# A change to a kernel

A Trainium2 kernel in raw Bass for eight cores. Each change is traced through the code before it is run; then its result is given, and at the end why.

## The inputs

From the reference program:

~~~python
D_MODEL = 1024
BATCH = 8
SEQ = 4096
DEPTH = 2
DEC_BATCH = 8
DEC_SEQ = 64
PAST_LEN = 1024
Q_BLOCK = 128
FOX_HEADS = 8
FOX_HEAD_DIM = 64
FOX_DIM = FOX_HEADS * FOX_HEAD_DIM
CONV_DIM = 512
CONV_WIDTH = 3
GMLP_CHUNK = 128
GMLP_GROUPS = 8
GMLP_DIM = D_MODEL
GMLP_GROUP_DIM = GMLP_DIM // GMLP_GROUPS
MEM_LEN = 256
MEM_HEADS = 4
MEM_HEAD_DIM = 128
MEM_DIM = MEM_HEADS * MEM_HEAD_DIM
D_FF = ((8 * D_MODEL + 3 * 256 - 1) // (3 * 256)) * 256
N_EVEN = (DEPTH + 1) // 2
N_ODD = DEPTH // 2
DEEPNORM_ALPHA = (2 * DEPTH) ** 0.25
DEEPNORM_BETA = (8 * DEPTH) ** -0.25
LN_EPS = 1e-5
EVEN_SPLITS = (FOX_DIM, 2 * FOX_DIM, 3 * FOX_DIM, 3 * FOX_DIM + FOX_HEADS,
               3 * FOX_DIM + FOX_HEADS + CONV_DIM, 3 * FOX_DIM + FOX_HEADS + 2 * CONV_DIM)
EVEN_IN_DIM = 3 * FOX_DIM + FOX_HEADS + 3 * CONV_DIM
def setup_inputs(seed: int = 0) -> dict:
    key = jax.random.key(seed)
    ks = iter(jax.random.split(key, 40))
    nrm = lambda shape, s=1.0: jax.random.normal(next(ks), shape, jnp.float32) * s
    d = D_MODEL
    return {
        'x_prompt': nrm((BATCH, SEQ, d)),
        'x_sample': nrm((DEC_BATCH, DEC_SEQ, d)),
        'cache_fox_k': nrm((N_EVEN, DEC_BATCH, PAST_LEN, FOX_HEADS, FOX_HEAD_DIM)),
        'cache_fox_v': nrm((N_EVEN, DEC_BATCH, PAST_LEN, FOX_HEADS, FOX_HEAD_DIM)),
        'cache_fox_logf': jax.nn.log_sigmoid(nrm((N_EVEN, DEC_BATCH, PAST_LEN, FOX_HEADS)) + 2.5),
        'state_conv': nrm((N_EVEN, DEC_BATCH, CONV_WIDTH - 1, CONV_DIM), 0.5),
        'cache_mem_k': nrm((DEPTH, DEC_BATCH, MEM_LEN, MEM_HEADS, MEM_HEAD_DIM)),
        'cache_mem_v': nrm((DEPTH, DEC_BATCH, MEM_LEN, MEM_HEADS, MEM_HEAD_DIM)),
        'mem_prompt': nrm((BATCH, MEM_LEN, d)),
        'w_in_even': nrm((N_EVEN, d, EVEN_IN_DIM), d ** -0.5),
        'b_forget': jax.random.uniform(next(ks), (N_EVEN, FOX_HEADS), jnp.float32, 1.0, 4.0),
        'conv_w': nrm((N_EVEN, CONV_WIDTH, CONV_DIM), CONV_WIDTH ** -0.5),
        'w_out_even': nrm((N_EVEN, FOX_DIM + CONV_DIM, d), (FOX_DIM + CONV_DIM) ** -0.5 * DEEPNORM_BETA),
        'w_in_odd': nrm((N_ODD, d, 2 * GMLP_DIM), d ** -0.5),
        'b_in_odd': nrm((N_ODD, 2 * GMLP_DIM), 0.02),
        'gmlp_norm_g': 1.0 + nrm((N_ODD, GMLP_DIM), 0.02),
        'gmlp_norm_b': nrm((N_ODD, GMLP_DIM), 0.02),
        'gmlp_w_s': nrm((N_ODD, GMLP_GROUPS, GMLP_CHUNK, GMLP_CHUNK), GMLP_CHUNK ** -0.5),
        'gmlp_b_s': 1.0 + nrm((N_ODD, GMLP_GROUPS, GMLP_CHUNK), 0.02),
        'w_out_odd': nrm((N_ODD, GMLP_DIM, d), GMLP_DIM ** -0.5 * DEEPNORM_BETA),
        'mem_w_q': nrm((DEPTH, d, MEM_DIM), d ** -0.5),
        'mem_w_k': nrm((DEPTH, d, MEM_DIM), d ** -0.5),
        'mem_w_v': nrm((DEPTH, d, MEM_DIM), d ** -0.5),
        'mem_w_o': nrm((DEPTH, MEM_DIM, d), MEM_DIM ** -0.5 * DEEPNORM_BETA),
        'ffn_w_gate': nrm((DEPTH, d, D_FF), d ** -0.5),
        'ffn_w_up': nrm((DEPTH, d, D_FF), d ** -0.5),
        'ffn_w_down': nrm((DEPTH, D_FF, d), D_FF ** -0.5 * DEEPNORM_BETA),
        'ln_g': 1.0 + nrm((DEPTH, 3, d), 0.02),
        'ln_b': nrm((DEPTH, 3, d), 0.02),
    }
~~~

## The kernel

This version passes the check below. Parts that the changes do not touch are left out, as marked.

~~~python
import contextlib
from dataclasses import dataclass
import numpy as np
import concourse.bass as bass
import concourse.mybir as mybir
from concourse.bass_utils import run_bass_kernel_spmd
F32 = mybir.dt.float32
BF16 = mybir.dt.bfloat16
AF = mybir.ActivationFunctionType
ALU = mybir.AluOpType
NTILE = 8
SMP = 8
ALPHA = float((2 * 2) ** 0.25)
EPS = 1e-5
MSC = float(128 ** -0.5)
TOK = 4160
WSPEC = {
    'win0': (1024, 3080), 'wout0': (1024, 1024), 'win1': (1024, 2048), 'wout1': (1024, 1024),
}
for _l in range(2):
    WSPEC[f'mq{_l}'] = (1024, 512); WSPEC[f'mk{_l}'] = (1024, 512); WSPEC[f'mv{_l}'] = (1024, 512)
    WSPEC[f'mo{_l}'] = (512, 1024)
    WSPEC[f'fg{_l}'] = (1024, 2816); WSPEC[f'fu{_l}'] = (1024, 2816); WSPEC[f'fd{_l}'] = (2816, 1024)
BIG = 210944
class Counts:
    def __init__(self, known):
        self.known = known
        self.at = {}
        self.n = {}
        self.bank = {}
    def mark(self, sem, key, by):
        self.n[sem] = self.n.get(sem, 0) + by
        self.at[sem, key] = self.n[sem]
        return by
class Lane:
    def __init__(self, e, name, sems, counts):
        self.e = e
        self.name = name
        self.sems = sems
        self.counts = counts
        self.seen = {}
    def wait_ge(self, sem, key):
        if not self.counts.known:
            return
        v = self.counts.known[sem, key]
        if v > self.seen.get(sem, 0):
            self.seen[sem] = v
            self.e.wait_ge(self.sems[sem], v)
    def done(self, key):
        return self.sems[self.name], self.counts.mark(self.name, key, 1)
    def landed(self, sem, key):
        return self.sems[sem], self.counts.mark(sem, key, 16)
# ... lines 53 to 62 left out
ORDER = [0, SMP, 1, 2, 3, 4, 5, 6, 7]
TAG = {t: ORDER.index(t) for t in ORDER}
def cols_of(t):
    return (4096, 64) if t == SMP else (t * 512, 512)
FFN_TILES = [(i * 384, 384) for i in range(10)] + [(3840, 320)]
XSEQ = [(t, s) for t in ORDER for s in range(1 if t == SMP else 4)]
XIDX = {k: i for i, k in enumerate(XSEQ)}
XSLOT = {k: i % 2 for i, k in enumerate(XSEQ)}
STGSEQ = [(p, t, s) for t in ORDER for p in ('kt', 'vt') for s in range(1 if t == SMP else 4)]
STGIDX = {k: i for i, k in enumerate(STGSEQ)}
PIECES = [(4096, 64, SMP)] + [(t * 512 + j * 256, 256, t) for t in range(NTILE) for j in range(2)]
def piece_stages(u):
    out = [(('lx', u), -0.60)]
    for m in range(4):
        out += [(('wo', u, m, q), 0.02 + 0.13 * m + 0.03 * q) for q in range(4)]
    out += [(('st', u, 0), 0.62), (('sub', u, 0, 0), 0.64), (('rs', u, 0), 0.66), (('sub', u, 0, 1), 0.66), (('mul', u, 0, 0), 0.72),
            (('mul', u, 0, 1), 0.75), (('aff', u, 0, 0), 0.78), (('xb', u, 0), 0.79), (('aff', u, 0, 1), 0.82), (('xb', u, 1), 0.83)]
    for m in range(2):
        out += [(('mq', u, m, q), 1.0 + 0.07 * m + 0.015 * q) for q in range(4)]
    for h in range(4):
        out += [(('sm', u, h), 1.17 + 0.12 * h), (('om', u, h), 1.23 + 0.12 * h)]
    for m in range(4):
        out += [(('mo', u, m, q), 1.67 + 0.05 * m + 0.02 * q) for q in range(2)]
    out += [(('st', u, 1), 1.92), (('sub', u, 1, 0), 1.94), (('rs', u, 1), 1.96), (('sub', u, 1, 1), 1.96), (('mul', u, 1, 0), 2.02),
            (('mul', u, 1, 1), 2.05), (('aff', u, 1, 0), 2.08), (('aff', u, 1, 1), 2.11), (('sp', u), 2.13)]
    return out
def attention_order():
    steps = [(t, c, b) for t in range(NTILE) for c in range(4) for b in range(4 * t + 4)]
    n = len(steps)
    turn = (n - 18) / 16.5
    begin = [18 + turn * u for u in range(15)] + [n, n + 0.62 * turn]
    for u, (_, _, t) in enumerate(PIECES):
        assert t == SMP or u >= 15 or begin[u] >= 8 * (t + 1) * (t + 2) + 7
    places = {}
    for u in range(len(PIECES)):
        for k, (stage, at) in enumerate(piece_stages(u)):
            places.setdefault(max(18 if u < 3 else 0, int(begin[u] + at * turn)), []).append((begin[u] + at * turn, u, k, stage))
    for u, (_, _, t) in enumerate(PIECES[1:15], 1):
        at = max(begin[u] - 0.5 * turn, 8 * (t + 1) * (t + 2) + 4)
        places.setdefault(int(at), []).append((at, u, 0, ('lc', u)))
    out = [('bias', 0), ('aug', 0, 0), ('aug', 0, 1), ('aug', 0, 2), ('aug', 0, 3)]
    out += [('qt', 0, c) for c in range(4)]
    for g, (t, c, b) in enumerate(steps):
        if b == 0 and c == 0 and t == 1:
            out += [('mem', 'T', 0)] + [('mem', p, l) for l in range(2) for p in ('k', 'v')] + [('mem', 's', 0)]
        if b == 0 and c == 1 and t + 1 < NTILE:
            out.append(('bias', t + 1))
        if b == 0 and c > 0 and t + 1 < NTILE:
            out += [('qt', t + 1, c - 1), ('aug', t + 1, c - 1)]
        if b == 0 and c == 0 and t > 0:
            out += [('qt', t, 3), ('aug', t, 3)]
        out.append(('S', g))
        out += [p[3] for p in sorted(places.pop(g, []))]
        if g >= 2:
            out.append(('PV', g - 2))
            if steps[g - 2][1] == 3 and steps[g - 2][2] == 4 * steps[g - 2][0] + 3:
                out.append(('cs', steps[g - 2][0]))
    out += [('PV', n - 2), ('PV', n - 1), ('cs', 7), ('lc', 15), ('lc', 16), ('free',)]
    for g in sorted(places):
        out += [p[3] for p in sorted(places[g])]
    return steps, out
STEPS, ATT = attention_order()
def ffn_order(l):
    out = []
    n = len(FFN_TILES)
    def norm_of(i):
        at = {3: [('st', i)], 4: [('sub', i, 0)], 5: [('rs', i), ('sub', i, 1)], 6: [('mul', i, 0)], 7: [('mul', i, 1)]}
        for c in range(8):
            at.setdefault(7 + c, []).append(('aff', i, c))
        if l == 0:
            at[15] = [('sp', i)]
        else:
            for s in range(3):
                at[16 + 2 * s] = [('y', i, s)]
        return at
    for i in range(n):
        out.append(('ld', i))
        at = norm_of(i - 1) if i > 0 else {}
        for f in range(22):
            out.append(('gu', i, f))
            out += at.get(f, [])
        if i == n - 1:
            out.append(('free',))
        for m in range(8):
            out.append(('dn', i, m))
    for f, stages in sorted(norm_of(n - 1).items()):
        out += stages
    return out
def gmlp_order():
# ... lines 152 to 154 left out
    for i in range(last + 1):
# ... lines 156 to 158 left out
        if t is None:
            out.append(('free', 1))
        else:
            out.append(('ld', t))
        for s in range(4):
            if s < nsub:
                out.append(('v', t, s))
            if q is not None:
                if s < 2:
                    out.append(('mul', q, 1, s))
                out += [('aff', q, 1, 2 * s), ('aff', q, 1, 2 * s + 1)]
        if q is not None:
            out.append(('sp', q))
        if t is not None:
            out.append(('lx', t))
        if p is not None:
            out.append(('st', p, 0))
        for c in range(8):
            if t is not None:
                out.append(('u', t, c))
            if c == 0 and t is not None:
                out.append(('vs', t))
            if c == 1:
                if p is not None:
                    out += [('sub', p, 0, 0), ('rs', p, 0), ('sub', p, 0, 1)]
                if t is not None:
                    out.append(('vr', t))
            if c == 3 and p is not None:
                out.append(('mul', p, 0, 0))
# ... lines 188 to 211 left out
GMLP = gmlp_order()
FFN = [ffn_order(0), ffn_order(1)]
def build_once(known):
    nc = bass.Bass("TRN2", target_bir_lowering=False)
    din = lambda name, shape: nc.dram_tensor(name, list(shape), F32, kind="ExternalInput").ap()
    dout = lambda name, shape: nc.dram_tensor(name, list(shape), F32, kind="ExternalOutput").ap()
# ... lines 218 to 232 left out
    hid = lambda name, shape, dt: nc.dram_tensor(name, list(shape), dt, kind="Internal").ap()
    XD = [hid(f'x_{k}', (128, 8, TOK), F32) for k in range(4)]
    QD = hid('q_d', (128, 4, 4096), BF16); CVD = hid('cv_d', (128, 4, 4096), BF16); ATD = hid('at_d', (128, 4, 4096), BF16)
    MKD = hid('mk_d', (128, 4, 256), BF16); MVD = hid('mv_d', (128, 2, 512), BF16)
    counts = Counts(known)
    es = contextlib.ExitStack()
    with es:
        sb = lambda name, shape, dt: es.enter_context(nc.sbuf_tensor(name, list(shape), dt))
# ... lines 241 to 244 left out
        PS = [es.enter_context(nc.psum_tensor(f'ps{i}', [128, 512], F32)) for i in range(8)]
        def view(off, shape, dt):
            n = int(np.prod(shape))
            a = big[:, off // 2: off // 2 + n] if dt == BF16 else big[:, off // 2: off // 2 + 2 * n].bitcast(F32)
            if len(shape) == 2:
                return a.rearrange("p (a b) -> p a b", a=shape[0])
            if len(shape) == 3:
                return a.rearrange("p (a b c) -> p a b c", a=shape[0], b=shape[1])
            return a
        KT = view(0, (4, 4096), BF16)
# ... lines 255 to 279 left out
        FR = [view(209152 + i * 64, (4, 4), F32) for i in range(2)]
# ... lines 281 to 291 left out
        catA = [view(147456 + i * 4096, (4, 512), BF16) for i in range(2)]
        Pb = [view(156032 + i * 2048, (2, 512), BF16) for i in range(4)]
        aug = view(164224, (4, 384), BF16)
        QT = view(167296, (4, 512), BF16)
        QM = view(171392, (4, 256), BF16); OM = view(173440, (4, 256), BF16)
        PM = [view(175488 + i * 1024, (2, 256), BF16) for i in range(2)]
        Nu = view(177536, (512,), F32); De = view(179584, (512,), F32); Rc = view(181632, (512,), F32); Rm0 = view(183680, (256,), F32)
# ... lines 299 to 303 left out
        HT = view(135168, (22, 384), BF16)
# ... lines 305 to 318 left out
        UT = view(108544, (8, 512), BF16); VN = view(116736, (4, 1024), BF16); GT = view(124928, (8, 512), BF16)
# ... lines 320 to 347 left out
        sems = {n: es.enter_context(nc.semaphore('s_' + n)) for n in names}
        block = es.enter_context(nc.Block())
        def tensor_program(pe):
# ... lines 351 to 353 left out
            def claim(b, key, *by):
                for who, k in freed.get(b, ()):
                    pe.wait_ge(who, k)
                freed[b] = by
                counts.bank[key] = b
                return PS[b]
            def rotate(banks, key, *by):
                i = turn.get(banks, 0)
                turn[banks] = i + 1
                return claim(banks[i % len(banks)], key, *by)
            def chain(out, ks, lhs, rhs, first, last):
                for kc in ks:
                    i = mm(out, lhsT=lhs(kc), rhs=rhs(kc), start=(kc == first), stop=(kc == last))
                return i
            def moments(ln, n, N, banks):
                pe.wait_ge('pool', ('sum', ln))
                b6 = rotate(banks, ('mean', ln), ('dve', ('mu', ln)))
                b7 = rotate(banks, ('msq', ln), ('dve', ('var', ln)))
                mm(b6[:, 0:n], lhsT=inv_b[:, :], rhs=N.sbf[:, 0:n], start=True, stop=True)
                mm(b7[:, 0:n], lhsT=inv_b[:, :], rhs=N.qbf[:, 0:n], start=True, stop=True).then_inc(*pe.done(('st', ln)))
            ALL = tuple(range(8))
            def xpose(i, subs):
                t = ORDER[i]
                sw = 64 if t == SMP else 128
                for s in subs:
                    slot = XSLOT[t, s]
                    pe.wait_ge(f'xi{slot}', ('x', t, s))
                    for half in range(2):
                        ps = rotate(ALL, ('xin', t, s, half), ('act', ('xin', t, s, half)))
                        for q in range(4):
                            c = half * 4 + q
                            last = tr(out=ps[:, q * 128:q * 128 + sw], in_=xin[slot][0:sw, c * 128:(c + 1) * 128], identity=ident[0:sw, 0:sw])
                        last.then_inc(*pe.done(('xin', t, s, half)))
# ... lines 387 to 477 left out
            SB = ((0, 1), (2, 3))
            FILL = (6, 7)
            TAIL = (6, 7, 0, 1, 2, 3)
            def fill_bank(u, part, key, *by):
                return rotate(TAIL, key, *by) if u >= 15 else claim(6 + part, key, *by)
            for it in ATT:
# ... lines 484 to 553 left out
                elif kind == 'sm':
                    _, u, h = it
                    _, n, t = PIECES[u]
                    K = memKTs0 if t == SMP else memKT0
# ... lines 558 to 560 left out
                    for mb in range(2):
                        last = mm(ps[:, mb * n:(mb + 1) * n], lhsT=K[:, h, mb * 128:(mb + 1) * 128], rhs=QM[:, h, 0:n], start=True, stop=True)
                    last.then_inc(*pe.done(('sm', u, h)))
                elif kind == 'om':
                    _, u, h = it
                    _, n, t = PIECES[u]
                    V = memVs0 if t == SMP else memV0
# ... lines 568 to 572 left out
                    for mb in range(2):
                        last = mm(ps[:, n:2 * n], lhsT=ones_b[:, :], rhs=PM[h % 2][:, mb, 0:n], start=(mb == 0), stop=(mb == 1))
                    last.then_inc(*pe.done(('om', u, h)))
                elif kind == 'mo':
                    _, u, m, q = it
                    n = PIECES[u][1]
                    if q == 0:
                        pe.wait_ge('wt4', ('mo0', 0))
                        pm_ = fill_bank(u, 1, ('proj', (u, 0, 1), m), ('dve', ('res', (u, 0, 1), m)))
                        pe.wait_ge('dve', ('om', u, 3))
                    ch = 2 * m + q
                    last = chain(pm_[:, q * n:(q + 1) * n], range(4), lambda kc: mo0[:, kc, ch * 128:(ch + 1) * 128], lambda kc: OM[:, kc, 0:n], 0, 3)
# ... lines 585 to 668 left out
            for it in GMLP:
# ... lines 670 to 721 left out
                elif kind == 'sm':
                    h = it[2]
                    K = memKTs1 if t == SMP else memKT1
# ... lines 725 to 729 left out
                elif kind == 'om':
                    h = it[2]
                    V = memVs1 if t == SMP else memV1
# ... lines 733 to 750 left out
        def scalar_program(act):
            bank = lambda key: PS[counts.bank[key]]
            run = act.e.activation
            def stage(key, n_rows):
                i = STGIDX[key]
                act.wait_ge('pe', key)
                if key[0] == 'vt':
                    act.wait_ge('dve', key)
                if i >= 4:
                    act.wait_ge(f'so{i % 4}', STGSEQ[i - 4])
                act.e.copy(out=stg[i % 4][0:n_rows, :], in_=bank(key)[0:n_rows, :]).then_inc(*act.done(key))
            def square(ln, m, n, x, N, prior):
                act.wait_ge('dve', ('res', ln, m))
                if m >= 2:
                    act.wait_ge('pool', ('qa', ln, max(1, m - 2)))
                elif prior is not None:
                    act.wait_ge('pool', ('sum', prior))
                run(out=N.sq[m % 2][:, 0:n], in_=x[:, m, 0:n], func=AF.Square).then_inc(*act.done(('sq', ln, m)))
            def deviation(ln, n, N):
                act.wait_ge('dve', ('var', ln))
                run(out=N.rstd[:, 0:n], in_=N.var[:, 0:n], func=AF.Ln, bias=EPS).then_inc(*act.done(('lnv', ln)))
                act.wait_ge('act', ('lnv', ln))
                run(out=N.rstd[:, 0:n], in_=N.rstd[:, 0:n], func=AF.Exp, scale=-0.5).then_inc(*act.done(('rstd', ln)))
            def affine(ln, n, x, l, k, c):
                act.wait_ge('dve', ('nrm', ln, c // 4))
                run(out=x[:, c, 0:n], in_=x[:, c, 0:n], func=AF.Identity, bias=lnb(l, k, c), scale=lng(l, k, c)).then_inc(*act.done(('aff', ln, c)))
            def evict_x(i, subs):
                t = ORDER[i]
                sw = 64 if t == SMP else 128
                for s in subs:
                    for half in range(2):
                        act.wait_ge('pe', ('xin', t, s, half))
                        if i > 0:
                            act.wait_ge('x0s', ORDER[i - 1])
                            act.wait_ge('dve', ('xb', ORDER[i - 1], 0 if ORDER[i - 1] == SMP else 3))
                        act.e.copy(out=xTa[:, half * 4:half * 4 + 4, s * 128:s * 128 + sw],
                                   in_=four(bank(('xin', t, s, half))[:, :])[:, :, 0:sw]).then_inc(*act.done(('xin', t, s, half)))
# ... lines 788 to 793 left out
            for i, t in enumerate(ORDER):
# ... lines 795 to 816 left out
                act.wait_ge('dve', ('f', t))
                run(out=lt, in_=lt, func=AF.Exp, scale=-1.0).then_inc(*act.done(('fe', t)))
                act.wait_ge('act', ('fe', t))
                run(out=lt, in_=lt, func=AF.Ln, bias=1.0).then_inc(*act.done(('fl', t)))
                for cc in range(4):
                    act.wait_ge('pe', ('h', t, cc))
# ... lines 823 to 828 left out
                    act.wait_ge('act', 'colsB')
                    run(out=ca[cc % 2][:, 0:n], in_=pre[cc % 2][:, 0:n], func=AF.Copy, scale=cwcol(0, cc)).then_inc(*act.done(('ca', t, cc)))
                if t == SMP:
                    for j in range(4):
# ... lines 833 to 835 left out
                    for h in range(8):
                        act.wait_ge('dve', ('sadd', h))
                        if h >= 2:
                            act.wait_ge('pe', ('so', h - 2))
                        run(out=sP[h % 2][:, 0:8, :], in_=sS[h % 2][:, 0:8, :], func=AF.Exp)
                        run(out=sP[h % 2][0:64, 8, :], in_=sS[h % 2][0:64, 8, :], func=AF.Exp).then_inc(*act.done(('sexp', h)))
            act.wait_ge('dve', ('bg', 7, 3))
            act.wait_ge('qd', 7)
# ... lines 844 to 847 left out
            def mem_out(key):
                j = outs[0]
                outs[0] += 1
                if j >= 4:
                    act.wait_ge(f'mo{j % 4}', j - 4)
                act.e.copy(out=mst_out[j % 4][:, :], in_=bank(key)[:, :]).then_inc(*act.done(key))
            for it in ATT:
                kind = it[0]
                if kind == 'bias' and it[1] > 0:
                    act.wait_ge('dve', ('frd', it[1]))
                    run(out=FR[it[1] % 2][:, :, :], in_=FR[it[1] % 2][:, :, :], func=AF.Exp).then_inc(*act.done(('fr', it[1])))
                elif kind == 'S':
                    g = it[1]
                    t, c, b = STEPS[g]
                    qlo = max(0, b - 4 * t) * 128
                    act.wait_ge('pe', ('s', g))
                    act.wait_ge('dve', ('bias', t))
                    if g >= 4:
                        act.wait_ge('pe', ('pv', g - 4))
                    for e_ in range(2):
                        h = 2 * c + e_
                        run(out=Pb[g % 4][:, e_, qlo:512], in_=bank(('s', g, e_))[:, qlo:512], func=AF.Exp, bias=biasb[t % 2][:, b, h:h + 1],
                            scale=0.125).then_inc(*act.done(('exp', g, e_)))
                elif kind == 'rs':
                    _, u, k = it
                    deviation((u, 0, k), PIECES[u][1], norm1)
                elif kind == 'sm':
                    _, u, h = it
                    n = PIECES[u][1]
                    act.wait_ge('pe', ('sm', u, h))
                    if h >= 2:
                        act.wait_ge('pe', ('om', u, h - 2))
                    run(out=PM[h % 2][:, :, 0:n], in_=two(bank(('sm', u, h)), n), func=AF.Exp, scale=MSC).then_inc(*act.done(('pm', u, h)))
                elif kind == 'mem' and it[1] == 'T':
                    for mb in range(2):
                        act.wait_ge('pe', ('memT', mb))
                        act.e.copy(out=memT[:, :, mb * 128:(mb + 1) * 128],
                                   in_=asb(bank(('memT', mb))[:, :]).rearrange("p (c x) -> p c x", c=8)).then_inc(*act.done(('memT', mb)))
                elif kind == 'mem' and it[1] == 's':
                    act.wait_ge('pe', ('kms', 0))
                    act.e.copy(out=memKTs0[:, :, :], in_=asb(bank(('kms', 0))[:, :]).rearrange("p (c x) -> p c x", c=4)).then_inc(*act.done(('kms', 0)))
                elif kind == 'mem':
                    _, part, l = it
                    if part == 'k':
                        K = memKT0 if l == 0 else memX[0]
# ... lines 893 to 900 left out
            def feed_forward(l):
                ysn = [0]
                for it in FFN[l]:
# ... lines 904 to 907 left out
                    if kind == 'gu':
                        f = it[2]
                        act.wait_ge('pe', ('g', l, i, f))
                        if f >= 2:
                            act.wait_ge('dve', ('ht', l, i, f - 2))
                        run(out=sg[f % 2][:, 0:n], in_=bank(('g', l, i, f))[:, 0:n], func=AF.Silu).then_inc(*act.done(('sg', l, i, f)))
                    elif kind == 'dn':
                        square(ln, it[2], n, x, norm2, (i - 1, 'f', l) if i > 0 else None)
# ... lines 916 to 936 left out
            def recip(t, h, n):
                r = Rm[h % 2][:, 0:n]
                act.wait_ge('pe', ('om1', t, h))
                if h >= 2:
                    act.wait_ge('dve', ('om1', t, h - 2))
                run(out=r, in_=bank(('dm1', t, h))[:, 0:n], func=AF.Ln).then_inc(*act.done(('dml', t, h)))
                act.wait_ge('act', ('dml', t, h))
                run(out=r, in_=r, func=AF.Exp, scale=-1.0).then_inc(*act.done(('rcm', t, h)))
            for it in GMLP:
                kind = it[0]
# ... lines 947 to 953 left out
                if kind == 'v':
                    s = it[2]
                    act.wait_ge('dve', ('vb', t, s, 1))
                    run(out=vst[s][0:sw, :], in_=vst[s][0:sw, :], func=AF.Gelu).then_inc(*act.done(('vg', t, s)))
                elif kind == 'vr':
                    act.wait_ge('dve', ('vm', t, nsub - 1))
                    run(out=rs4[0:sw, 0:nsub], in_=mvar[0:sw, 0:nsub, 1], func=AF.Ln, bias=EPS).then_inc(*act.done(('vln', t)))
                    act.wait_ge('act', ('vln', t))
                    run(out=rs4[0:sw, 0:nsub], in_=rs4[0:sw, 0:nsub], func=AF.Exp, scale=-0.5).then_inc(*act.done(('vrs', t)))
                elif kind == 'u':
                    c = it[2]
                    act.wait_ge('pe', ('u', t, c))
                    run(out=UT[:, c, 0:n], in_=bank(('u', t, c))[:, 0:n], func=AF.Gelu, bias=bincol(c)).then_inc(*act.done(('u', t, c)))
                elif kind in ('wo', 'mo'):
                    ln = (t, 1, 0 if kind == 'wo' else 1)
# ... lines 969 to 972 left out
                    elif prior[0] is not None:
                        act.wait_ge('pool', ('qa', prior[0], 3))
                    run(out=norm3.sq[m % 2][:, 0:n], in_=x[:, m, 0:n], func=AF.Square).then_inc(*act.done(('sq', ln, m)))
                    if m == 7:
                        prior[0] = ln
                elif kind == 'rs':
                    deviation((t, 1, it[2]), n, norm3)
                elif kind == 'xb':
                    c = it[2]
                    ln = (t, 1, 0)
                    act.wait_ge('dve', ('nrm', ln, c // 4))
                    run(out=xbm[:, c, 0:n], in_=x[:, c, 0:n], func=AF.Identity, bias=lnb(1, 0, c), scale=lng(1, 0, c)).then_inc(*act.done(('xb', ln, c)))
                elif kind == 'aff':
                    _, _, k, c = it
# ... lines 987 to 993 left out
                elif kind == 'sm':
                    h = it[2]
                    for mb in range(2):
                        act.wait_ge('pe', ('sm1', t, h, mb))
                        if h >= 2:
                            act.wait_ge('pe', ('om1', t, h - 2))
                        run(out=PM1[(h % 2) * 2 + mb][:, 0:n], in_=bank(('sm1', t, h, mb))[:, 0:n], func=AF.Exp, scale=MSC).then_inc(*act.done(('pm1', t, h, mb)))
                elif kind == 'om':
                    recip(t, it[2], n)
            feed_forward(1)
        def vector_program(dve):
# ... lines 1005 to 1007 left out
            def residual(ln, m, n, x):
                dve.wait_ge('pe', ('proj', ln, m))
                stt(out=x[:, m, 0:n], in0=x[:, m, 0:n], scalar=ALPHA, in1=bank(('proj', ln, m))[:, 0:n],
                    op0=ALU.mult, op1=ALU.add).then_inc(*dve.done(('res', ln, m)))
            def moments(ln, n, N):
                dve.wait_ge('pe', ('st', ln))
                copy(out=N.mu[:, 0:n], in_=bank(('mean', ln))[:, 0:n]).then_inc(*dve.done(('mu', ln)))
                dve.wait_ge('dve', ('mu', ln))
                tt(out=N.var[:, 0:n], in0=N.mu[:, 0:n], in1=N.mu[:, 0:n], op=ALU.mult).then_inc(*dve.done(('mm', ln)))
                dve.wait_ge('dve', ('mm', ln))
                tt(out=N.var[:, 0:n], in0=bank(('msq', ln))[:, 0:n], in1=N.var[:, 0:n], op=ALU.subtract).then_inc(*dve.done(('var', ln)))
            def center(ln, n, x, N, h):
                v = x[:, 4 * h:4 * h + 4, 0:n]
                tt(out=v, in0=v, in1=wide(N.mu, 4, n), op=ALU.subtract).then_inc(*dve.done(('sub', ln, h)))
            def scale_up(ln, n, x, N, h):
                v = x[:, 4 * h:4 * h + 4, 0:n]
                dve.wait_ge('act', ('rstd', ln))
                dve.wait_ge('dve', ('sub', ln, h))
                tt(out=v, in0=v, in1=wide(N.rstd, 4, n), op=ALU.mult).then_inc(*dve.done(('nrm', ln, h)))
            def normalize(ln, n, x, N):
                for h in range(2):
                    v = x[:, 4 * h:4 * h + 4, 0:n]
                    tt(out=v, in0=v, in1=wide(N.mu, 4, n), op=ALU.subtract).then_inc(*dve.done(('sub', ln, h)))
                dve.wait_ge('act', ('rstd', ln))
                for h in range(2):
                    v = x[:, 4 * h:4 * h + 4, 0:n]
                    dve.wait_ge('dve', ('sub', ln, h))
                    tt(out=v, in0=v, in1=wide(N.rstd, 4, n), op=ALU.mult).then_inc(*dve.done(('nrm', ln, h)))
            def cast_x(i, subs):
                t = ORDER[i]
                sw = 64 if t == SMP else 128
                for s in subs:
                    dve.wait_ge('act', ('xin', t, s, 1))
                    copy(out=xba[i % 2][:, :, s * 128:s * 128 + sw], in_=xTa[:, :, s * 128:s * 128 + sw]).then_inc(*dve.done(('xb', t, s)))
            cast_x(0, (0, 1, 2, 3))
            for i, t in enumerate(ORDER):
# ... lines 1044 to 1108 left out
                if t == SMP:
                    dve.wait_ge('dve', 'bias_s')
                    for h in range(9):
# ... lines 1112 to 1122 left out
                        if h > 0:
# ... lines 1124 to 1129 left out
                            if g > 0:
                                dve.wait_ge('dve', ('scat', g - 1))
                            dve.e.reciprocal(out=r, in_=ps[lo:lo + 64, 64:128]).then_inc(*dve.done(('srec', g)))
                            dve.wait_ge('dve', ('srec', g))
                            tt(out=catS[lo:lo + 64, c, :], in0=ps[lo:lo + 64, 0:64], in1=r, op=ALU.mult).then_inc(*dve.done(('scat', g)))
# ... lines 1135 to 1137 left out
            def mask(g):
                t, c, b = STEPS[g]
                if b >= 4 * t:
                    q0 = (b - 4 * t) * 128
                    p = Pb[g % 4][:, :, q0:q0 + 128]
                    dve.wait_ge('act', ('exp', g, 1))
                    tt(out=p, in0=p, in1=wide(mask_b, 2, 128), op=ALU.mult).then_inc(*dve.done(('mask', g)))
# ... lines 1145 to 1147 left out
            for it in ATT:
# ... lines 1149 to 1181 left out
                elif kind == 'PV':
                    g = it[1]
                    t, c, b = STEPS[g]
                    if g == len(STEPS) - 2:
                        mask(g + 1)
                    if b in (4 * t - 1, 4 * t + 3):
                        dve.wait_ge('pe', ('pv', g))
                    if b == 4 * t - 1:
                        dve.wait_ge('act', ('fr', t))
                        dve.wait_ge('dve', ('cat', t, c - 1) if c > 0 else ('cat', t - 1, 3))
                        f = FR[t % 2][:, :, c].unsqueeze(2).to_broadcast([128, 4, 128])
                        tt(out=four(Nu[:, :]), in0=four(bank(('o', t, c))[:, :]), in1=f, op=ALU.mult).then_inc(*dve.done(('evac', t, c, 'past')))
                        tt(out=four(De[:, :]), in0=four(bank(('den', t, c))[:, :]), in1=f, op=ALU.mult).then_inc(*dve.done(('rec', t, c, 'past')))
                    elif b == 4 * t + 3:
                        if (t, c) != (0, 0):
                            dve.wait_ge('dve', ('cat', t, c - 1) if c > 0 else ('cat', t - 1, 3))
                        if t >= 2:
                            dve.wait_ge('ats', t - 2)
                        if t == 0:
                            copy(out=De[:, :], in_=bank(('den', t, c))[:, :]).then_inc(*dve.done(('rec', t, c, 'now')))
                            copy(out=Nu[:, :], in_=bank(('o', t, c))[:, :]).then_inc(*dve.done(('evac', t, c, 'now')))
                        else:
                            dve.wait_ge('dve', ('rec', t, c, 'past'))
                            tt(out=De[:, :], in0=bank(('den', t, c))[:, :], in1=De[:, :], op=ALU.add).then_inc(*dve.done(('rec', t, c, 'now')))
                            tt(out=Nu[:, :], in0=bank(('o', t, c))[:, :], in1=Nu[:, :], op=ALU.add).then_inc(*dve.done(('evac', t, c, 'now')))
                        dve.wait_ge('dve', ('rec', t, c, 'now'))
                        dve.e.reciprocal(out=Rc[:, :], in_=De[:, :]).then_inc(*dve.done(('rcp', t, c)))
                        dve.wait_ge('dve', ('evac', t, c, 'now'))
                        dve.wait_ge('dve', ('rcp', t, c))
                        tt(out=catA[t % 2][:, c, :], in0=Nu[:, :], in1=Rc[:, :], op=ALU.mult).then_inc(*dve.done(('cat', t, c)))
                elif kind in ('wo', 'mo') and it[3] == (3 if kind == 'wo' else 1):
                    _, u, m, _ = it
                    n = PIECES[u][1]
                    ln = (u, 0, 0 if kind == 'wo' else 1)
                    x = xTp[u % 3][:, 2 * m:2 * m + 2, 0:n]
                    if kind == 'wo':
                        dve.wait_ge(f'xt{u % 3}', ('x', u))
                    else:
                        dve.wait_ge('dve', ('aff', (u, 0, 0), 7))
                        dve.wait_ge('pool', ('xb', (u, 0, 0), 1))
                    dve.wait_ge('pe', ('proj', ln, m))
                    stt(out=x, in0=x, scalar=ALPHA, in1=two(bank(('proj', ln, m)), n), op0=ALU.mult, op1=ALU.add).then_inc(*dve.done(('res', ln, m)))
                elif kind == 'st':
                    _, u, k = it
                    ln = (u, 0, k)
                    n = PIECES[u][1]
                    ps = bank(('mom', ln))
                    dve.wait_ge('pe', ('st', ln))
# ... lines 1230 to 1234 left out
                elif kind == 'sub':
                    _, u, k, h = it
                    center((u, 0, k), PIECES[u][1], xTp[u % 3], norm1, h)
                elif kind == 'mul':
                    _, u, k, h = it
                    scale_up((u, 0, k), PIECES[u][1], xTp[u % 3], norm1, h)
                elif kind == 'aff':
                    _, u, k, h = it
                    n = PIECES[u][1]
                    ln = (u, 0, k)
                    x = xTp[u % 3]
                    dve.wait_ge('dve', ('nrm', ln, h))
                    for c in range(4 * h, 4 * h + 4):
                        ts(out=x[:, c, 0:n], in0=x[:, c, 0:n], scalar1=lng(0, k, c), scalar2=lnb(0, k, c), op0=ALU.mult, op1=ALU.add).then_inc(*dve.done(('aff', ln, c)))
                elif kind == 'mq' and it[3] == 3:
                    _, u, m, _ = it
                    n = PIECES[u][1]
                    dve.wait_ge('pe', ('qm', u, m))
                    copy(out=QM[:, 2 * m:2 * m + 2, 0:n], in_=two(bank(('qm', u, m)), n)).then_inc(*dve.done(('qm', u, m)))
                elif kind == 'om':
                    _, u, h = it
                    n = PIECES[u][1]
                    ps = bank(('om', u, h))
                    dve.wait_ge('pe', ('om', u, h))
                    if h > 0:
                        dve.wait_ge('dve', ('om', u, h - 1))
                    dve.e.reciprocal(out=Rm0[:, 0:n], in_=ps[:, n:2 * n]).then_inc(*dve.done(('rcm', u, h)))
                    dve.wait_ge('dve', ('rcm', u, h))
                    tt(out=OM[:, h, 0:n], in0=ps[:, 0:n], in1=Rm0[:, 0:n], op=ALU.mult).then_inc(*dve.done(('om', u, h)))
                elif kind == 'mem' and it[1] == 'v':
                    l = it[2]
                    V = memV0 if l == 0 else memX[1]
                    for mb in range(2):
                        dve.wait_ge('pe', ('mv', l, mb))
                        copy(out=V[:, mb, :], in_=bank(('mv', l, mb))[:, :]).then_inc(*dve.done(('mv', l, mb)))
            def feed_forward(l):
                for it in FFN[l]:
                    kind, i = it[0], (it[1] if len(it) > 1 else 0)
                    c0, n = FFN_TILES[i]
                    ln = (i, 'f', l)
                    x = xTf[i % 2]
                    if kind == 'gu':
                        f = it[2]
# ... lines 1278 to 1299 left out
            def v_moments(t, s, sw):
                for half in range(2):
                    dve.wait_ge('act', ('vg', t, s))
                    last = dve.e.bn_stats(out=bns[0:sw, s, half, :], in_=vst[s][0:sw, half * 512:(half + 1) * 512])
                last.then_inc(*dve.done(('bn', t, s)))
                dve.wait_ge('dve', ('bn', t, s))
                dve.e.bn_aggr(out=mvar[0:sw, s, :], in_=bns[0:sw, s, :, :]).then_inc(*dve.done(('vm', t, s)))
            for it in GMLP:
                kind = it[0]
                if kind == 'free':
                    continue
                t = it[1]
# ... lines 1312 to 1367 left out
                elif kind == 'om':
                    h = it[2]
                    dve.wait_ge('pe', ('om1', t, h))
                    dve.wait_ge('act', ('rcm', t, h))
                    tt(out=OM1[:, h, 0:n], in0=bank(('om1', t, h))[:, 0:n], in1=Rm[h % 2][:, 0:n], op=ALU.mult).then_inc(*dve.done(('om1', t, h)))
            feed_forward(1)
        def pool_program(pool):
            e = pool.e
            tt = e.tensor_tensor
            def wload(i, key, dst, src):
                e.dma_start(out=dst, in_=src).then_inc(*pool.landed(f'wt{i}', key))
            W = {n: W32[n].rearrange("(kc p) m -> p kc m", p=128) for n in WSPEC}
# ... lines 1380 to 1443 left out
            for it in ATT:
# ... lines 1445 to 1482 left out
                elif kind == 'free':
                    pool.wait_ge('pe', ('pv', len(STEPS) - 1))
                    ffn_weights(pool, 0, 'g', range(5))
                    pool.wait_ge('ats', 7)
                    ffn_x(pool, 0, 0)
                    ffn_weights(pool, 0, 'u', range(5))
# ... lines 1489 to 1534 left out
        def ffn_weights(pool, l, part, blocks):
            src = {'g': f'fg{l}', 'u': f'fu{l}', 'd': f'fd{l}'}[part]
            dst, s0 = {'g': (fg, 0), 'u': (fu, 11), 'd': (fd, 22)}[part]
            w = W32[src].rearrange("(kc p) m -> p kc m", p=128)
            for j in blocks:
                pool.e.dma_start(out=dst[:, j, :, :], in_=w[:, :, j * 256:(j + 1) * 256]).then_inc(*pool.landed(f'wt{s0 + j}', ('ffn', l, part, j)))
        def ffn_x(pool, l, i):
            c0, n = FFN_TILES[i]
            if i >= 2:
                pool.wait_ge('pe', ('u', l, i - 2, 21))
            pool.e.dma_start(out=xbf[i % 2][:, :, 0:n], in_=XD[1 if l == 0 else 3][:, :, c0:c0 + n]).then_inc(*pool.landed(f'xb{i % 2}', ('ffn', l, i)))
        def gmlp_x(pool, t):
            c0, n = cols_of(t)
            i = TAG[t]
            if i >= 2:
                pool.wait_ge('pe', ('u', ORDER[i - 2], 7))
            need = min(10, (c0 + n - 1) // 384)
            for j in (need, need - 1):
                if j >= 0:
                    pool.wait_ge(f'xs{j % 2}', ('x2', j))
            pool.e.dma_start(out=xbg[i % 2][:, :, 0:n], in_=XD[2][:, :, c0:c0 + n]).then_inc(*pool.landed(f'xb{i % 2}', ('gmlp', t)))
        def gmlp_weights(pool):
            W = {n: W32[n].rearrange("(kc p) m -> p kc m", p=128) for n in ('win1', 'wout1', 'mq1', 'mo1')}
            pool.wait_ge('pe', ('u', 0, 10, 21))
            gmlp_x(pool, 0)
            for j in (4, 5, 6, 7, 0, 1, 2, 3):
                pool.e.dma_start(out=win1[:, :, j * 256:(j + 1) * 256], in_=W['win1'][:, :, j * 256:(j + 1) * 256]).then_inc(*pool.landed(f'wt{j}', ('win1', j)))
            pool.e.dma_start(out=wout1, in_=W['wout1']).then_inc(*pool.landed('wt8', ('wout1', 0)))
            pool.e.dma_start(out=mq1, in_=W['mq1']).then_inc(*pool.landed('wt9', ('mq1', 0)))
            pool.e.dma_start(out=mo1, in_=W['mo1']).then_inc(*pool.landed('wt10', ('mo1', 0)))
            pool.e.dma_start(out=kms1, in_=cmk[1].rearrange("(a p) d -> p a d", p=128)).then_inc(*pool.landed('kms1', 0))
            pool.e.dma_start(out=memVs1, in_=cmv[1].rearrange("(a p) d -> p a d", p=128)).then_inc(*pool.landed('mvs1', 0))
        def feed_sums(pool, l, add_up, at_free):
            prior = None
            for it in FFN[l]:
                if it[0] == 'ld' and it[1] + 1 < len(FFN_TILES):
                    ffn_x(pool, l, it[1] + 1)
                elif it[0] == 'dn':
                    _, i, m = it
                    ln = (i, 'f', l)
                    add_up(ln, m, FFN_TILES[i][1], xTf[i % 2], norm2, False, prior)
                    prior = ln if m == 7 else prior
                elif it[0] == 'free' and at_free is not None:
                    at_free(pool)
        def sync_program(sp):
            dma = sp.e.dma_start
            loaded = [0]
            def load_to(k):
                while loaded[0] <= min(k, len(XSEQ) - 1):
                    j = loaded[0]
                    loaded[0] += 1
                    t, s = XSEQ[j]
                    tok0, n = cols_of(t)
                    sw = 64 if t == SMP else 128
                    if j >= 2:
                        sp.wait_ge('pe', ('xin',) + XSEQ[j - 2] + (1,))
                    src = xs if t == SMP else xp[tok0 + s * 128:tok0 + s * 128 + sw, :]
                    dma(out=xin[j % 2][0:sw, :], in_=src).then_inc(*sp.landed(f'xi{j % 2}', ('x', t, s)))
            def spill_x0(i):
                t = ORDER[i]
                tok0, n = cols_of(t)
                sp.wait_ge('act', ('xin', t, 0 if t == SMP else 3, 1))
                dma(out=XD[0][:, :, tok0:tok0 + n], in_=xTa[:, :, 0:n]).then_inc(*sp.landed('x0s', t))
# ... lines 1598 to 1650 left out
            for it in ATT:
# ... lines 1652 to 1657 left out
                elif kind == 'cs':
                    t = it[1]
                    sp.wait_ge('dve', ('cat', t, 3))
                    dma(out=ATD[:, :, t * 512:(t + 1) * 512], in_=catA[t % 2][:, :, :]).then_inc(*sp.landed('ats', t))
                elif kind == 'lx':
                    u = it[1]
# ... lines 1664 to 1671 left out
                elif kind == 'lc':
# ... lines 1673 to 1676 left out
                    sp.wait_ge('pe', ('mv', 1, 1))
                    sp.wait_ge('ats', t)
                    dma(out=catL[u % 2][:, 0:4, 0:n], in_=ATD[:, :, c0:c0 + n]).then_inc(*sp.landed(f'cl{u % 2}', ('at', u)))
                    dma(out=catL[u % 2][:, 4:8, 0:n], in_=CVD[:, :, c0:c0 + n]).then_inc(*sp.landed(f'cl{u % 2}', ('cv', u)))
# ... lines 1681 to 1774 left out
        def _(e):
            tensor_program(Lane(e, 'pe', sems, counts))
        @block.scalar
        def _(e):
            scalar_program(Lane(e, 'act', sems, counts))
        @block.vector
        def _(e):
            vector_program(Lane(e, 'dve', sems, counts))
        @block.gpsimd
        def _(e):
            pool_program(Lane(e, 'pool', sems, counts))
        @block.sync
        def _(e):
            sync_program(Lane(e, 'sp', sems, counts))
    return nc, counts
def build_program():
    _, counted = build_once({})
    return build_once(counted.at)[0]
# ... lines 1793 to 1821 left out
_CACHE = {}
def kernel(**inputs):
# ... lines 1824 to 1829 left out
    R = res.results
# ... lines 1831 to 1847 left out
~~~

## The check

Each version is built for the chip and then run in the instruction-level simulator with its race detector on. The run must end, and the outputs must be finite and agree with the reference within bounds. A version can fail by a data race, a semaphore race, a deadlock, NaN or inf, wrong values, a read of memory that it has not written, or a refusal by the build. The simulator fills memory that was never written with NaN and refuses most reads of bytes that still belong to an earlier tile.

## Change 1, to the kernel above

~~~diff
--- before.py
+++ after.py
@@ -80,7 +80,7 @@
     for m in range(2):
         out += [(('mq', u, m, q), 1.0 + 0.07 * m + 0.015 * q) for q in range(4)]
     for h in range(4):
-        out += [(('sm', u, h), 1.17 + 0.12 * h), (('om', u, h), 1.23 + 0.12 * h)]
+        out += [(('sm', u, h), 1.17 + 0.12 * h), (('om', u, h), 1.23 + 0.12 * h), (('or', u, h), 1.25 + 0.12 * h)]
     for m in range(4):
         out += [(('mo', u, m, q), 1.67 + 0.05 * m + 0.02 * q) for q in range(2)]
     out += [(('st', u, 1), 1.92), (('sub', u, 1, 0), 1.94), (('rs', u, 1), 1.96), (('sub', u, 1, 1), 1.96), (('mul', u, 1, 0), 2.02),
@@ -115,9 +115,11 @@
         out += [p[3] for p in sorted(places.pop(g, []))]
         if g >= 2:
             out.append(('PV', g - 2))
-            if steps[g - 2][1] == 3 and steps[g - 2][2] == 4 * steps[g - 2][0] + 3:
-                out.append(('cs', steps[g - 2][0]))
-    out += [('PV', n - 2), ('PV', n - 1), ('cs', 7), ('lc', 15), ('lc', 16), ('free',)]
+        if g >= 4 and steps[g - 4][2] == 4 * steps[g - 4][0] + 3:
+            out.append(('rc',) + steps[g - 4][0:2])
+            if steps[g - 4][1] == 3:
+                out.append(('cs', steps[g - 4][0]))
+    out += [('PV', n - 2), ('PV', n - 1), ('rc', 7, 3), ('cs', 7), ('lc', 15), ('lc', 16), ('free',)]
     for g in sorted(places):
         out += [p[3] for p in sorted(places[g])]
     return steps, out
@@ -868,6 +870,23 @@
                         h = 2 * c + e_
                         run(out=Pb[g % 4][:, e_, qlo:512], in_=bank(('s', g, e_))[:, qlo:512], func=AF.Exp, bias=biasb[t % 2][:, b, h:h + 1],
                             scale=0.125).then_inc(*act.done(('exp', g, e_)))
+                elif kind == 'rc':
+                    _, t, c = it
+                    act.wait_ge('dve', ('rec', t, c, 'now'))
+                    if (t, c) != (0, 0):
+                        act.wait_ge('dve', ('cat', t, c - 1) if c > 0 else ('cat', t - 1, 3))
+                    run(out=Rc[:, :], in_=De[:, :], func=AF.Ln).then_inc(*act.done(('rcl', t, c)))
+                    act.wait_ge('act', ('rcl', t, c))
+                    run(out=Rc[:, :], in_=Rc[:, :], func=AF.Exp, scale=-1.0).then_inc(*act.done(('rcp', t, c)))
+                elif kind == 'or':
+                    _, u, h = it
+                    n = PIECES[u][1]
+                    act.wait_ge('pe', ('om', u, h))
+                    if (u, h) != (0, 0):
+                        act.wait_ge('dve', ('om', u, h - 1) if h > 0 else ('om', u - 1, 3))
+                    run(out=Rm0[:, 0:n], in_=bank(('om', u, h))[:, n:2 * n], func=AF.Ln).then_inc(*act.done(('rml', u, h)))
+                    act.wait_ge('act', ('rml', u, h))
+                    run(out=Rm0[:, 0:n], in_=Rm0[:, 0:n], func=AF.Exp, scale=-1.0).then_inc(*act.done(('rcm', u, h)))
                 elif kind == 'rs':
                     _, u, k = it
                     deviation((u, 0, k), PIECES[u][1], norm1)
@@ -1195,8 +1214,6 @@
                     elif b == 4 * t + 3:
                         if (t, c) != (0, 0):
                             dve.wait_ge('dve', ('cat', t, c - 1) if c > 0 else ('cat', t - 1, 3))
-                        if t >= 2:
-                            dve.wait_ge('ats', t - 2)
                         if t == 0:
                             copy(out=De[:, :], in_=bank(('den', t, c))[:, :]).then_inc(*dve.done(('rec', t, c, 'now')))
                             copy(out=Nu[:, :], in_=bank(('o', t, c))[:, :]).then_inc(*dve.done(('evac', t, c, 'now')))
@@ -1204,11 +1221,13 @@
                             dve.wait_ge('dve', ('rec', t, c, 'past'))
                             tt(out=De[:, :], in0=bank(('den', t, c))[:, :], in1=De[:, :], op=ALU.add).then_inc(*dve.done(('rec', t, c, 'now')))
                             tt(out=Nu[:, :], in0=bank(('o', t, c))[:, :], in1=Nu[:, :], op=ALU.add).then_inc(*dve.done(('evac', t, c, 'now')))
-                        dve.wait_ge('dve', ('rec', t, c, 'now'))
-                        dve.e.reciprocal(out=Rc[:, :], in_=De[:, :]).then_inc(*dve.done(('rcp', t, c)))
-                        dve.wait_ge('dve', ('evac', t, c, 'now'))
-                        dve.wait_ge('dve', ('rcp', t, c))
-                        tt(out=catA[t % 2][:, c, :], in0=Nu[:, :], in1=Rc[:, :], op=ALU.mult).then_inc(*dve.done(('cat', t, c)))
+                elif kind == 'rc':
+                    _, t, c = it
+                    if t >= 2:
+                        dve.wait_ge('ats', t - 2)
+                    dve.wait_ge('dve', ('evac', t, c, 'now'))
+                    dve.wait_ge('act', ('rcp', t, c))
+                    tt(out=catA[t % 2][:, c, :], in0=Nu[:, :], in1=Rc[:, :], op=ALU.mult).then_inc(*dve.done(('cat', t, c)))
                 elif kind in ('wo', 'mo') and it[3] == (3 if kind == 'wo' else 1):
                     _, u, m, _ = it
                     n = PIECES[u][1]
@@ -1251,15 +1270,12 @@
                     n = PIECES[u][1]
                     dve.wait_ge('pe', ('qm', u, m))
                     copy(out=QM[:, 2 * m:2 * m + 2, 0:n], in_=two(bank(('qm', u, m)), n)).then_inc(*dve.done(('qm', u, m)))
-                elif kind == 'om':
+                elif kind == 'or':
                     _, u, h = it
                     n = PIECES[u][1]
                     ps = bank(('om', u, h))
                     dve.wait_ge('pe', ('om', u, h))
-                    if h > 0:
-                        dve.wait_ge('dve', ('om', u, h - 1))
-                    dve.e.reciprocal(out=Rm0[:, 0:n], in_=ps[:, n:2 * n]).then_inc(*dve.done(('rcm', u, h)))
-                    dve.wait_ge('dve', ('rcm', u, h))
+                    dve.wait_ge('act', ('rcm', u, h))
                     tt(out=OM[:, h, 0:n], in0=ps[:, 0:n], in1=Rm0[:, 0:n], op=ALU.mult).then_inc(*dve.done(('om', u, h)))
                 elif kind == 'mem' and it[1] == 'v':
                     l = it[2]
~~~

### Trace

1. The diff, hunk by hunk.
   - `piece_stages`: adds `('or', u, h)` at 1.25 + 0.12h, after `om` at 1.23 + 0.12h.
   - `attention_order`: adds `('rc', t, c)`, emitted at g when step g-4 ends a (t, c). `cs` moves there from g-2, and the tail gets `('rc', 7, 3)`.
   - `scalar_program`: an `rc` branch (De to Rc by Ln, then Exp scale -1; keys `rcl`, `rcp`) and an `or` branch (om bank columns n:2n to Rm0 by Ln, Exp; keys `rml`, `rcm`).
   - `vector_program` PV: loses the `ats` wait, the reciprocal and the catA multiply. A new `rc` branch has `ats`, `evac`, `('act', ('rcp', t, c))` and the multiply.
   - `vector_program` om becomes `or`: loses the reciprocal and its self-wait, and gains `dve.wait_ge('act', ('rcm', u, h))`.

2. Order of `rc`. Take (0,0), steps 0 to 3, with e = 3. PV 3 is emitted at g = 5 and `rc` (0,0) at g = 7, after PV 5, which is b = 1 of (0,1). The next write of De is at PV 7, emitted at g = 9. For t = 1 the next write is the past branch at b = 3, PV e+4, emitted at g = e+6, again after `rc` at e+4. The last, (7,3), has e = n-1, which no g-4 reaches; the tail adds it after PV n-1. Each (t, c) has exactly one `rc`, before the next De write.

3. De, Nu and Rc across engines. ACT waits for `('rec', t, c, 'now')` before it reads De. Can DVE overwrite De while Ln reads it? The next De write is preceded by `dve.wait_ge('dve', ('cat', t, c - 1) ...)`, and that cat waited for `('act', ('rcp', t, c))`, which follows Ln. Rc is rewritten only after ACT's wait on the previous cat. The in-place Exp waits for `rcl`. These buffers are ordered.

4. The moved `ats` wait and `cs`. catA[t % 2] is written only in DVE's `rc`, directly after `dve.wait_ge('ats', t - 2)`, so the buffer is still protected. SP's `cs` is at iteration e+4. `lc` is placed at int(at) with at >= 8(t+1)(t+2)+4, that is e+5 or later, so the store that `lc` waits for precedes it on SP's list. For 15 and 16, `lc` follows `('cs', 7)`. No cycle here.

5. Operands. ACT Ln and Exp on fp32 SBUF are legal, and the Trainium skill's PSUM page lets ScalarE read PSUM. The read `bank(('om', u, h))[:, n:2 * n]` follows `act.wait_ge('pe', ('om', u, h))`; those columns are written by the ones_b matmuls before that increment. DVE reads the same bank only after its wait on `rcm`, so that pair would not meet in the bank. Sums of exponentials are positive, so Ln is finite. Rm0 has 256 floats and n <= 256. Which keys release the om bank is in lines 568 to 572, left out.

6. Rm0 reuse. ACT's Ln for (u, h) waits for `('om', u, h - 1)`, or `('om', u - 1, 3)` for h = 0. In list order `or` (u-1, 3) lies at 0.61 of piece u's turn, before 1.25. Pieces 15 and 16 start 0.62 of a turn apart: `or` (15,3) is at 1.61 and `or` (16,0) at 1.87. The write after read is ordered, provided each wait has the intended value.

7. The intended values: which number does `wait_ge` look up? `Counts.mark` stores `self.at[sem, key] = self.n[sem]`, so a key marked twice on one semaphore keeps only its last count. The second build takes all waits from `counted.at`. The new ACT keys need checking against keys that ACT already marks.
   - `('rcl', t, c)`, `('rml', u, h)` and `('rcp', t, c)`: no printed line of ACT marks these otherwise.
   - `('rcm', u, h)`: `recip`, in the same `scalar_program`, ends with `.then_inc(*act.done(('rcm', t, h)))`. Before the change the attention phase marked `('rcm', u, h)` on `dve`, another semaphore, so the two never met. Now both are on `act`.

8. Do the tuples coincide? In attention u runs 0 to 16 and h 0 to 3. In GMLP t is a tile identifier: `gmlp_x` uses `cols_of(t)` and waits on `('u', ORDER[i - 2], 7)`, so t takes the values 0 to 8 of ORDER; `recip(t, it[2], n)` has head h. Parts of `gmlp_order` are left out, but DVE's printed `om` branch waits for `('act', ('rcm', t, h))` for its t and h, so tiles and heads are the indices. The tuple ('rcm', 0, 0) is thus marked at `or` (0, 0) in the ATT loop and again by `recip` in the GMLP loop, which comes after the whole ATT loop and after `feed_forward` is defined. The GMLP mark wins, with a much larger count.

9. Following the first piece. At `or` (0, 0), PIECES[0] = (4096, 64, 8), n = 64:
   - ACT passes `('pe', ('om', 0, 0))`, runs Ln and Exp, and increments `act` as it should.
   - DVE executes `dve.wait_ge('act', ('rcm', 0, 0))`. The looked-up value is the GMLP count, which is above every count that ACT reaches in the ATT loop. DVE stops here, and `('om', 0, 0)` is not marked.
   - ACT goes on to `or` (0, 1). Since (0, 1) != (0, 0) and h > 0, it waits for `('dve', ('om', 0, 0))`, which DVE would mark only after its own wait.
   ACT cannot reach GMLP without DVE, and DVE waits for ACT in GMLP. Other ACT waits, such as the mask and bias chain behind S, depend on DVE too and may stop ACT even sooner. Either way the cycle is closed on every schedule.

10. Could DVE's `seen` skip the wait? `if v > self.seen.get(sem, 0)` skips only when an equal or larger `act` count was already waited for; DVE's earlier `act` waits are on keys of the projection and attention phases, with smaller counts. The wait is emitted. The first build, with `known` empty, emits no waits and raises nothing, so the doubled key goes unnoticed there.

11. Weighing. The De, Rc, catA and `cs` moves close in steps 2 to 4, and operands in step 5. The certain fault is the doubled `('rcm', ·, ·)` key on the `act` semaphore: DVE's first `or` waits for an increment that ACT makes only in the GMLP phase, and ACT waits for DVE. It is met at the first piece, before any wrong value could reach an output. The forecast is a deadlock.

Verdict before the run: it deadlocks (chance of passing: 3 in 100).

### Result

The version deadlocked.

~~~text
DeadlockException: Deadlock detected!
simulate(): machine quiescent with 5 timeline(s) still parked — deadlock:
  Core 0: DVE waits for ACT, ACT waits for PE, PE waits for DVE.
  Core 0: DVE is stuck at I-36320 (EventSemaphore, just before kernel.py:1279): s_act (Sem101) is 471 and must be >= 2314. ACT I-29362 (Activation, kernel.py:899) would add 1, but comes 1 instruction after I-29361, where ACT is stuck; 2994 more instructions would add to it.
  Core 0: ACT is stuck at I-29361 (EventSemaphore, just before kernel.py:899): s_pe (Sem100) is 499 and must be >= 500. PE I-4159 (Matmult, kernel.py:564) would add 1, but comes 2 instructions after I-4157, where PE is stuck; 3112 more instructions would add to it.
  Core 0: PE is stuck at I-4157 (EventSemaphore, just before kernel.py:564): s_dve (Sem102) is 468 and must be >= 469. DVE I-36321 (TensorTensor, kernel.py:1279) would add 1, but comes 1 instruction after I-36320, where DVE is stuck; 2405 more instructions would add to it.
  Core 0: PL is stuck at I-41036 (EventSemaphore, just before kernel.py:1481): s_dve (Sem102) is 468 and must be >= 473. DVE I-36321 (TensorTensor, kernel.py:1279) would add 1, but comes 1 instruction after I-36320, where DVE is stuck; 2405 more instructions would add to it.
  Core 0: SP is stuck at I-43505 (EventSemaphore, just before kernel.py:1673): s_pe (Sem100) is 499 and must be >= 526. PE I-4159 (Matmult, kernel.py:564) would add 1, but comes 2 instructions after I-4157, where PE is stuck; 3112 more instructions would add to it.
~~~

## Trying a fix

Steps 7 to 9 found this: DVE's 2314 on s_act is the GMLP count of ('rcm', 0, 0). ACT actually stops earlier than `or` (0, 1), at `sm` (0, 1), wanting PE's 500; PE wants DVE's 469, ('om', 0, 0). The attention mark needs its own key.

~~~diff
--- before.py
+++ after.py
@@ -887,5 +887,5 @@
                     run(out=Rm0[:, 0:n], in_=bank(('om', u, h))[:, n:2 * n], func=AF.Ln).then_inc(*act.done(('rml', u, h)))
                     act.wait_ge('act', ('rml', u, h))
-                    run(out=Rm0[:, 0:n], in_=Rm0[:, 0:n], func=AF.Exp, scale=-1.0).then_inc(*act.done(('rcm', u, h)))
+                    run(out=Rm0[:, 0:n], in_=Rm0[:, 0:n], func=AF.Exp, scale=-1.0).then_inc(*act.done(('rma', u, h)))
                 elif kind == 'rs':
                     _, u, k = it
@@ -1276,5 +1276,5 @@
                     ps = bank(('om', u, h))
                     dve.wait_ge('pe', ('om', u, h))
-                    dve.wait_ge('act', ('rcm', u, h))
+                    dve.wait_ge('act', ('rma', u, h))
                     tt(out=OM[:, h, 0:n], in0=ps[:, 0:n], in1=Rm0[:, 0:n], op=ALU.mult).then_inc(*dve.done(('om', u, h)))
                 elif kind == 'mem' and it[1] == 'v':
~~~

DVE's wait now takes the count of the attention Exp itself, which ACT reaches from earlier list items only, and `recip` keeps 'rcm' alone. No increment is added, so all other counts stay. The remaining risk is a left-out line that marks 'rma', or a fault behind the first stop, such as the tail with pieces 15 and 16. The list order there appears sound, so a pass is likely. Chance of passing: 90 in 100.

The patched version passed the check.

The pass confirms that the doubled key on `act` was the whole fault the check could meet, and that no fault of the moved `rc`, `cs` and `or` work showed behind it; the patched version was not run on a chip. The patch cures: each DVE wait now asks for its own Exp's count. No overlap and no part of the change is given up. Renaming the key in `recip` and in every wait for that mark would also serve: the GMLP `om` wait of DVE is printed, and any wait in the left-out lines, such as one that frees the bank, would have to follow.

## Why change 1 failed

The deciding rule comes from the code: `Counts.mark` keeps one count per semaphore and key, so the later mark of a key is the one that the second build waits for.

Before the change the attention `rcm` was marked on `dve`, a different table entry, while `recip` marked its own on `act`.

A chip would hang too: the wait value is in the program, and the Trainium skill's page on debugging hangs lists unsatisfiable semaphore waits as a cause of hangs (not run).

The trace in hindsight. The forecast was right. Steps 7 and 8 decided it: the same tuple marked twice on `act`.

Step 9 names the wrong stop: "ACT goes on to `or` (0, 1)". In the list `sm` (0, 1) at 1.29 precedes `or` (0, 1) at 1.37, and ACT is parked at the `sm` activation. The step's remark that ACT may stop sooner was right, but not through the S chain it named.

Step 6 says `or` (u-1, 3) "lies at 0.61 of piece u's turn". For u = 15 it is -0.89, since begin[15] is n, 2.5 turns after begin[14], and for u = 16 it is 0.99; the order still holds.

Step 8 rested partly on `gmlp_order`, which is left out in part; the value 2314 against 471 supports it. The pass of the patched version agrees with steps 2 to 5.

To carry over. When a change adds a completion mark to a semaphore, moves one there or renames its key, search every phase that marks on that semaphore for the same key tuple: a table that keeps one count per semaphore and key lets a later phase overwrite it, and the earlier wait then asks for a count that only the later phase reaches, which is a deadlock when that phase depends on the waiter.
